# A change to a kernel

A Trainium2 kernel in raw Bass. Each change is traced through the code before it is run; then its result is given, and at the end why.

## The inputs

From the reference program:

~~~python
D_MODEL = 1024
BATCH = 1
SEQ = 256
DEPTH = 4
N_MIXERS = 3
N_LAYERS_A = (DEPTH + 2) // 3
N_LAYERS_B = (DEPTH + 1) // 3
N_LAYERS_C = DEPTH // 3
A_HEADS = 8
A_DK = 128
A_DV = 128
A_QK_W = A_HEADS * A_DK
A_V_W = A_HEADS * A_DV
A_CONV = 4
A_CHUNK = 64
A_IN_W = 2 * A_QK_W + 2 * A_V_W + 2 * A_HEADS
B_DH = 64
B_HEADS = D_MODEL // (2 * B_DH)
B_BLOCK = 128
REL_BUCKETS = 32
REL_MAX_DIST = 128
C_CHUNK = 128
C_HALF = 2 * D_MODEL
C_GROUPS = 8
C_GW = C_HALF // C_GROUPS
N_EXPERTS = 16
N_GROUPS = 4
EXPERTS_PER_GROUP = N_EXPERTS // N_GROUPS
TOP_K = 2
D_EXPERT = 512
DN_ALPHA = (2 * DEPTH) ** 0.25
DN_BETA = (8 * DEPTH) ** -0.25
EPS = 1e-5
kernel_name = "hybrid_deltanet_diffattn_gmlp_groupmoe"
_drawn_inputs = setup_inputs
def setup_inputs(seed: int = 0) -> dict:
    key = jax.random.key(seed)
    ks = iter(jax.random.split(key, 40))
    f32 = jnp.float32
    def nrm(shape, scale):
        return jax.random.normal(next(ks), shape, f32) * scale
    def gain(shape):
        return 1.0 + nrm(shape, 0.02)
    nA, nB, nC = N_LAYERS_A, N_LAYERS_B, N_LAYERS_C
    a_decay = jax.random.uniform(next(ks), (nA, A_HEADS), f32, 1.0, 16.0)
    dt = jnp.exp(jax.random.uniform(next(ks), (nA, A_HEADS), f32, math.log(1e-3), math.log(1e-1)))
    return {
        "x": nrm((BATCH, SEQ, D_MODEL), 1.0),
        "ln_mix_g": gain((DEPTH, D_MODEL)),
        "ln_mix_b": nrm((DEPTH, D_MODEL), 0.02),
        "ln_ffn_g": gain((DEPTH, D_MODEL)),
        "ln_ffn_b": nrm((DEPTH, D_MODEL), 0.02),
        "a_w_in": nrm((nA, D_MODEL, A_IN_W), D_MODEL ** -0.5),
        "a_conv": nrm((nA, A_CONV, 2 * A_QK_W + A_V_W), A_CONV ** -0.5),
        "a_a_log": jnp.log(a_decay),
        "a_dt_bias": dt + jnp.log(-jnp.expm1(-dt)),
        "a_norm_g": gain((nA, A_DV)),
        "a_w_out": nrm((nA, A_V_W, D_MODEL), A_V_W ** -0.5 * DN_BETA),
        "b_w_in": nrm((nB, D_MODEL, 3 * D_MODEL), D_MODEL ** -0.5),
        "b_lambda": nrm((nB, 4, B_DH), 0.1),
        "b_norm_g": gain((nB, 2 * B_DH)),
        "b_w_out": nrm((nB, D_MODEL, D_MODEL), D_MODEL ** -0.5 * DN_BETA),
        "rel_bias": nrm((REL_BUCKETS, B_HEADS), 0.2),
        "c_w_in": nrm((nC, D_MODEL, 2 * C_HALF), D_MODEL ** -0.5),
        "c_ln_g": gain((nC, C_HALF)),
        "c_ln_b": nrm((nC, C_HALF), 0.02),
        "c_w_s": nrm((nC, C_GROUPS, C_CHUNK, C_CHUNK), C_CHUNK ** -0.5),
        "c_b_s": gain((nC, C_GROUPS, C_CHUNK)),
        "c_w_out": nrm((nC, C_HALF, D_MODEL), C_HALF ** -0.5 * DN_BETA),
        "w_router": nrm((D_MODEL, N_EXPERTS), D_MODEL ** -0.5),
        "router_bias": nrm((N_EXPERTS,), 0.01),
        "e_w1": nrm((DEPTH, N_EXPERTS, D_MODEL, D_EXPERT), D_MODEL ** -0.5),
        "e_w3": nrm((DEPTH, N_EXPERTS, D_MODEL, D_EXPERT), D_MODEL ** -0.5),
        "e_w2": nrm((DEPTH, N_EXPERTS, D_EXPERT, D_MODEL), D_EXPERT ** -0.5 * DN_BETA),
    }
def setup_inputs(seed=0):
    import zlib
    import numpy as np
    out = dict(_drawn_inputs(seed))
    spreads = {}
    factors = {'a_norm_g': 2.977, 'b_norm_g': 3.091, 'c_ln_g': 21.365, 'c_ln_b': 46.419, 'c_b_s': 14.085}
    for name, (base, spread) in spreads.items():
        noise = np.random.default_rng([zlib.crc32(name.encode()), seed]).standard_normal(out[name].shape)
        drawn = base * np.exp(spread * noise) if base else spread * noise
        out[name] = __import__('jax').numpy.asarray(drawn.astype(out[name].dtype))
    for name, factor in factors.items():
        out[name] = (out[name] * factor).astype(out[name].dtype)
    return out
~~~

## The kernel

This version passes the check below. Parts that the changes do not touch are left out, as marked.

~~~python
import math
from contextlib import ExitStack
import concourse.bass as bass
from concourse import mybir
F32 = mybir.dt.float32
ACT = mybir.ActivationFunctionType
ALU = mybir.AluOpType
AX = mybir.AxisListType.X
P = 128
D = 1024
SEQ = 256
TT = SEQ // P
KC = D // P
# ... lines 14 to 16 left out
E = 16
# ... lines 18 to 20 left out
UNIT = 4096
# ... lines 22 to 26 left out
CAP = 64
# ... lines 28 to 47 left out
class Turns:
# ... lines 49 to 51 left out
    def take(self, bank, *key):
        self.at[key] = (bank, self.count[bank])
        self.count[bank] += 1
    def loop(self, key, per_pass, passes):
        self.at[key] = list(self.count)
        self.count = [c + n * passes for c, n in zip(self.count, per_pass)]
def plan(kinds, with_moe, w):
    turns, units = Turns(), []
    def unit(src, last):
        units.append((src, last))
# ... lines 62 to 73 left out
    for i, kind in enumerate(kinds):
# ... lines 75 to 112 left out
        elif kind == 1:
            win = w["b_w_in"][j]
            for u in range(4):
                for c in range(4 * u, 4 * u + 4):
                    turns.take(c % 4, "qkT", i, c)
                    if 4 <= c < 10:
                        turns.take(4 + c % 4, "flip", i, c - 4)
                unit(win[:, u * 512:(u + 1) * 512].rearrange("(k p) n -> p k n", p=P), ("qkT", i, 4 * u + 3))
            for nh in range(2):
                u = 4 + nh
                unit(win[:, u * 512:(u + 1) * 512].rearrange("(k p) n -> p k n", p=P), ("v", i, TT - 1, nh))
            for g in range(2):
                for m in range(2):
                    turns.take(2 * g + m, "lg", i, g, m)
            for h in range(HEADS):
                if h < 4:
                    turns.take(4 + h % 2, "v", i, h % 2, h // 2)
                if h + 2 < HEADS:
                    for m in range(2):
                        turns.take(2 * (h % 2) + m, "lg", i, h + 2, m)
                turns.take(4 + h % 2, "pT", i, h)
                if h:
                    turns.take(6 + (h - 1) % 2, "ob", i, h - 1)
            turns.take(7, "ob", i, HEADS - 1)
            heads_out(i, w["b_w_out"][j])
        else:
            win, wout = w["c_w_in"][j], w["c_w_out"][j]
            for u in (4, 5, 6, 7, 0, 1, 2, 3):
                for tt in range(TT):
                    turns.take(2 + (2 * u + tt) % 4, "z", i, u, tt)
                if u == 7:
                    for g in range(2):
                        turns.take(g, "wsT", i, g)
                unit(win[:, u * 512:(u + 1) * 512].rearrange("(k p) n -> p k n", p=P), ("z", i, u, TT - 1))
            for tt in range(TT):
                for g in range(4):
                    turns.take(g, "mix", i, tt, g)
            for g in range(8):
                turns.take(g % 4, "uT", i, g)
            for nh in range(2):
                for tt in range(TT):
                    turns.take(4 + 2 * tt + nh, "y", i, tt, nh)
                for kh in range(2):
                    unit(wout[kh * 1024:(kh + 1) * 1024, nh * 512:(nh + 1) * 512].rearrange("(k p) n -> p k n", p=P),
                         ("y", i, TT - 1, nh))
        for k in range(KC):
            turns.take(k, "ht", 2 * i + 1, k)
        if with_moe:
            turns.take(2, "rtq", i)
            turns.take(0, "rt", i)
            turns.take(1, "rank", i)
            for n in range(2):
                turns.take(n, "first", i, n)
            for k in range(KC):
                turns.take(CG_BANKS[k], "cg", i, k)
            turns.loop(("moe", i), PAIR_TURNS, E // 2)
            units.append(("moe", i))
        if i < len(kinds) - 1:
            for k in range(KC):
# ... lines 172 to 177 stand in the diff
    free = [(s, None) for s in range(SLOTS)]
# ... lines 179 to 185 stand in the diff
    for src, last in units:
        if not isinstance(src, str):
            put(n, src, *free.pop(0))
            free.append((where[n][0], last))
            n += 1
            continue
        i = last
        waiting = use_order()
        for slot, after in free + [(EARLY, None), (LATE, None)]:
            put((i,) + waiting.pop(0), None, slot, after)
        free = []
        for p in range(E // 2):
            for step, part in enumerate(((0, 1), (2, 3), None, (4,), (5,))):
                if part is None:
                    freed = [(HALVES, ("gathered", i))] if p == 0 else []
                else:
                    freed = [(where[i, p, q][0], ("moe", i, p, step + (step < 2))) for q in part]
                for slot, after in freed:
                    if waiting:
                        put((i,) + waiting.pop(0), None, slot, after)
                    elif slot < SLOTS:
                        free.append((slot, after))
    return loads, where
def trunk(nc, w, out, kinds=ALL_KINDS, with_moe=True):
    at, units = plan(kinds, with_moe, w)
    loads, where = place_units(units)
    n_layers = len(kinds)
    with ExitStack() as ctx:
        def sb(name, shape):
            return ctx.enter_context(nc.sbuf_tensor(name, shape, F32))
        def sem(name):
            return ctx.enter_context(nc.semaphore(name))
        ring = [sb(f"ring{s}", [P, 8, 512]) for s in range(SLOTS)]
        early_slot = sb("early_slot", [P, UNIT])
        H = sb("H", [P, TT, D])
        HT = sb("HT", [P, KC, SEQ])
        gB = sb("gB", [P, D])
        bB = sb("bB", [P, D])
        K_ = sb("consts_sb", [P, C_SB])
        ident = K_[:, C_ID:C_ID + P]
        neg_mask = K_[:, C_NEG:C_NEG + CHUNK]
        ident_chunk = K_[:, C_IDC:C_IDC + CHUNK]
        cum = K_[:, C_CUM:C_CUM + P]
        blk = K_[:, C_BLK:C_BLK + P]
        tri = K_[:, C_TRI:C_TRI + P]
        slot_no = K_[:, C_SLOT:C_SLOT + Q]
        fold = K_[:, C_FOLD:C_FOLD + E]
        chunk_base = K_[:, C_CHUNK:C_SB]
        onehot = bB[0:REL_BUCKETS + 1, 0:TOEP]
        work = sb("work", [P, 18432])
        pieces = [[r[:, :, :].rearrange("p a b -> p (a b)")] for r in ring]
        pieces += [[early_slot[:, :]], [work[:, 14336:18432]], [work[:, 0:2048], HT[:, :, :].rearrange("p a b -> p (a b)")]]
        def blocks_of(slot, n):
            return [x[:, c * (UNIT // n):(c + 1) * (UNIT // n)] for x in pieces[slot] for c in range(n // len(pieces[slot]))]
        lnrows = gB[2 * 32:, 0:P]
        mixrows = work[0:2 * DEPTH, 17408:18432]
        lncols = sb("lncols", [P, P])
        convrows = gB[0:96, P:3 * P].rearrange("p (a b) -> p a b", a=2)
# ... lines 244 to 268 left out
        before = sb("before", [P, 2, 8 + E])
# ... lines 270 to 285 left out
        Tig = Y
        kd = [EGB, Ktok[0]]
        cv = [work[:, 9216 + 256 * n:9472 + 256 * n] for n in range(4)]
        sq = [work[:, 10240 + 512 * n:10752 + 512 * n] for n in range(2)]
        lnr = [work[:, 11264 + 512 * n:11776 + 512 * n] for n in range(2)]
        O = vT
        OT = Vtok
        def half(x, hg):
            return x[:, 4 * hg:4 * hg + 4, :]
        def flat(x, hg):
            return x[:, 4 * hg:4 * hg + 4, :].rearrange("p a b -> p (a b)")
        def level(lv):
            return K_[:, C_LV + lv * CHUNK:C_LV + (lv + 1) * CHUNK]
        def rows_of(c):
            return slice(CHUNK * c, CHUNK * c + CHUNK)
        def wide(ps):
            return ps.rearrange("p (a b) -> p a b", b=P)
        def chunked(ps):
            return ps.rearrange("p (a b) -> p a b", b=CHUNK)
        bq, bk = view(0, HEADS, SEQ), view(2048, HEADS, SEQ)
        TB = work[:, 8192:8192 + HEADS * TOEP].rearrange("p (h k) -> p h k", h=HEADS)
        TBr = work[:, 15360:18432]
        flip = work[:, 15104:15232]
        L = [work[:, 11264 + 768 * n:11264 + 768 * n + 768].rearrange("p (m k) -> p m k", m=2) for n in range(2)]
        PA = [work[:, 12800 + 384 * n:12800 + 384 * n + 384] for n in range(2)]
        PT = [work[:, 13568 + 384 * n:13568 + 384 * n + 384] for n in range(2)]
        bO = view(14336, HEADS, SEQ)
        Vb = view(6144, TT, D)
        bOT = view(4096, HEADS, SEQ)
        u_ = view(0, TT, 2048)
        v_ = view(4096, TT, 2048)
        gC, bC = work[:, 8192:10240], work[:, 10240:12288]
        ws = view(12288, HEADS, P)
        wsT = view(13312, HEADS, P)
        uT = view(4096, 16, SEQ)
        logitT = work[:, 6144:6144 + SEQ]
        rateT = work[:, 7168:7168 + SEQ]
        selb = work[:, 2304:2560]
        iota2 = K_[:, C_IOTA:C_IOTA + 2 * CAP]
        XH = view(0, TT, D)
        rt = view(8192, 8, TT * E)
        rg = view(8448, 8, TT * GROUPS)
        pairs = work[:, 8704:9216]
        sel, selgT = view(2048, TT, 2 * CAP), work[:, 2560:2816]
        x_ = view(2816, KC, 2 * CAP)
        sil = [work[:, 3840:4352], work[:, 6784:7296]]
        h_ = [work[:, 4352:4864], work[:, 7296:7808]]
        hT = [view(4864, 4, CAP), view(7808, 4, CAP)]
        y_ = work[:, 5120:6144]
        m_sel, m_x = view(6144, TT, Q), view(6208, KC, Q)
        m_place = view(6464, TT, PASSES * (E + 2))
        m_sil, m_turned = [work[:, 8704 + 512 * n:9216 + 512 * n] for n in range(2)]
        m_y, m_selg = gB[:, 0:512], gB[:, 512:512 + TT * 2 * CAP].rearrange("p (a b) -> p a b", a=TT)
        m_h = bB[:, 0:512]
        xc = view(9728, KC, XC)
        xr = [y_] + [work[:, 9728 + 2 * XC + c * D:9728 + 2 * XC + (c + 1) * D] for c in range(3)]
        bank = [ctx.enter_context(nc.psum_tensor(f"bank{b}", [P, 512], F32)) for b in range(8)]
        filled = [sem(f"filled{b}") for b in range(8)]
        drained = [sem(f"drained{b}") for b in range(8)]
        slot_in = [sem(f"slot_in{s}") for s in range(SLOTS + 3)]
        params_in = sem("params_in")
        masks_in = sem("masks_in")
        ident_in = sem("ident_in")
        rows_for_cols = sem("rows_for_cols")
        x_ready = [sem(f"x_ready{tt}") for tt in range(TT)]
        first_in = [sem(f"first_in{c}") for c in range(4)]
        rows_in = sem("rows_in")
        rows_scaled = sem("rows_scaled")
        rel_out = sem("rel_out")
        toep_in = sem("toep_in")
        cpar_in = sem("cpar_in")
        consts_set = sem("consts_set")
        var_ready = sem("var_ready")
        rstd_ready = sem("rstd_ready")
        xhat_ready = sem("xhat_ready")
        h_ready = sem("h_ready")
        mask_ready = sem("mask_ready")
        sel_ready = sem("sel_ready")
        spread_set = sem("spread_set")
        spots_ready = sem("spots_ready")
        rows_out = sem("rows_out")
        rows_back = sem("rows_back")
        selb_step = sem("selb_step")
        silu_h = sem("silu_h")
        x_scaled = sem("x_scaled")
        x_moved = sem("x_moved")
        baton = sem("baton")
        weights_read = sem("weights_read")
        tap_ready = sem("tap_ready")
        silu_qkv = sem("silu_qkv")
        squares = sem("squares")
        rnorm = sem("rnorm")
        qk_normed = sem("qk_normed")
        ab_exp = sem("ab_exp")
        ab_mid = sem("ab_mid")
        gcol_ready = sem("gcol_ready")
        gexp = sem("gexp")
        gate_ready = sem("gate_ready")
        egb_ready = sem("egb_ready")
        decay = sem("decay")
        qdec = sem("qdec")
        masked = sem("masked")
        x_first = sem("x_first")
        x_turned = sem("x_turned")
        head_squares = sem("head_squares")
        head_gains = sem("head_gains")
        inv_done = sem("inv_done")
        kd_ready = sem("kd_ready")
        s_scaled = sem("s_scaled")
        scaled_rows = sem("scaled_rows")
        tig_ready = sem("tig_ready")
        state_read = sem("state_read")
        vnew_ready = sem("vnew_ready")
        ss_ready = sem("ss_ready")
        rms_ready = sem("rms_ready")
        o_ready = sem("o_ready")
        lam_dot = sem("lam_dot")
        lam_exp = sem("lam_exp")
        nmax = sem("nmax")
        probs = sem("probs")
        pa_ready = sem("pa_ready")
        v_ln = sem("v_ln")
        out_done = sem("out_done")
        v_chain = sem("v_chain")
        a_chain = sem("a_chain")
        p_chain = sem("p_chain")
        class Chain:
            def __init__(self, eng, s):
                self.eng, self.s, self.n = eng, s, 0
            def then(self, ins):
                ins.then_inc(self.s, 1)
                self.n += 1
            def wait(self):
                self.eng.wait_ge(self.s, self.n)
            def link(self, ins):
                self.then(ins)
                self.wait()
        def wait_data(eng, *key):
            b, n = at[key]
            eng.wait_ge(filled[b], n + 1)
            return bank[b]
        def wait_copy(eng, *key):
            b, n = at[key]
            eng.wait_ge(drained[b], n + 1)
        def reads(j, tt, c, hg):
            return 6 * j + 2 * (2 * tt + c - 1) + hg + 1
        def emptied(ins, *key):
            ins.then_inc(drained[at[key][0]], 1)
        choice_rows = nc.dram_tensor("choice_rows", [2 * SEQ, D], F32, kind="Internal").ap()
        scratch = nc.dram_tensor("toeplitz_rows", [HEADS, TOEP], F32, kind="Internal").ap()
        lnp = {1: ("ln_mix_g", "ln_mix_b"), 0: ("ln_ffn_g", "ln_ffn_b")}
        block = ctx.enter_context(nc.Block())
        @block.sync
        def _(sp):
            def load(s, src):
                sp.dma_start(ring[s][:, :, :], src).then_inc(slot_in[s], 16)
            def load_expert(s, i, p, q, skip=()):
                if q < 4:
                    e, m = p * 2 + q // 2, 4 * (q % 2)
                    flat_slot = [x[:, c * 2048:(c + 1) * 2048] for x in pieces[s] for c in range(2 // len(pieces[s]))]
# ... lines 446 to 453 stand in the diff
                    m = src.shape[1]
                    sp.dma_start(piece.rearrange("p (m n) -> p m n", m=m), src).then_inc(slot_in[s], 16)
            def release(last):
                if last[0] == "moe":
                    _, i, p, step = last
                    if p and step == 1:
                        sp.wait_ge(filled[4], at[("moe", i)][4] + p)
                    elif (p, step) == (E // 2 - 1, STEPS):
                        sp.wait_ge(filled[4], at[("moe", i)][4] + E // 2)
                    else:
                        sp.wait_ge(weights_read, p * STEPS + ((STEPS * (E // 2) - 1) * i + step))
                elif last[0] == "gathered":
                    b, n = at[("cg", last[1], KC - 1)]
                    sp.wait_ge(filled[b], n + 1)
                    sp.wait_ge(h_ready, 4 * last[1] + 4)
                else:
                    b, n = at[last]
                    sp.wait_ge(filled[b], n + 1)
            for tt in range(TT):
                sp.dma_start(H[:, tt, :], w["x"][0, tt * P:(tt + 1) * P, :]).then_inc(x_ready[tt], 16)
            brought = 0
            halves_key = {key[0]: key for key, src, slot, after in loads if slot == HALVES and after[0] == "gathered"}
            for key, src, slot, after in loads:
                if key == 1:
                    sp.wait_ge(rows_for_cols, N_ROWS)
                if after is not None and after[0] == "moe" and after[1] == brought:
                    sp.wait_ge(rows_out, 16 * 2 * TT * (brought + 1))
                    for c in range(4):
                        sp.dma_start(xr[c], choice_rows[c * P:(c + 1) * P, :]).then_inc(rows_back, 16)
                    brought += 1
                if after is not None:
                    release(after)
                elif slot == LATE:
                    b, n = at["y", key[0], TT - 1, 1]
                    sp.wait_ge(filled[b], n + 1)
                if src is None and slot == HALVES and after[0] == "gathered":
                    load_expert(slot, *key, (1,))
                elif src is None:
                    load_expert(slot, *key)
                    if slot == LATE and after is None:
                        b, n = at["rtq", key[0]]
                        sp.wait_ge(filled[b], n + 1)
                        load_expert(HALVES, *halves_key[key[0]], (0,))
                elif key == 0:
                    for c in range(4):
                        cs = slice(c * P, (c + 1) * P)
                        sp.dma_start(ring[slot][:, :, cs], src[:, :, cs]).then_inc(first_in[c], 16)
                else:
                    load(slot, src)
            for tt in range(TT):
                sp.wait_ge(h_ready, 2 * (2 * n_layers - (0 if with_moe else n_layers)) + tt + 1)
                sp.dma_start(out[0, tt * P:(tt + 1) * P, :], H[:, tt, :]).then_inc(out_done, 16)
            sp.wait_ge(out_done, 16 * TT)
        phases = []
        for i in range(n_layers):
            phases.append((2 * i + 1, 1, i))
            if with_moe:
                phases.append((2 * i + 2, 0, i))
        last_phase = phases[-1][0]
        def bcast(src, n):
            return bass.AP(tensor=src.tensor, offset=src.offset, ap=[[0, P], [1, n]])
        @block.gpsimd
        def _(pool):
# ... lines 517 to 558 left out
            def delta(i, j):
# ... lines 560 to 575 left out
                def mask(tt, lv):
                    for hg in range(2):
                        if lv > 2:
                            wait_data(pool, "Y", i, tt, lv - 2, hg)
                        elif tt:
# ... lines 581 to 608 left out
            for i, kind in enumerate(kinds):
# ... lines 610 to 616 left out
        def _(act):
# ... lines 618 to 621 left out
            for n, name in enumerate(("ln_mix_g", "ln_mix_b")):
                rows.append((mixrows[DEPTH * n:DEPTH * n + DEPTH, :], w[name]))
            for n, name in enumerate(("ln_ffn_g", "ln_ffn_b")):
# ... lines 625 to 655 left out
            def ln_rstd(parts=1):
                nonlocal rsq
                ahead(ACT.Sqrt)
                for n in range(parts):
                    ts = slice(n, n + 1) if parts == TT else slice(0, TT)
# ... lines 661 to 670 left out
            def delta(i, j, nn):
# ... lines 672 to 725 left out
                for tt in range(TT):
# ... lines 727 to 736 left out
                    for hg in range(2):
                        for key, dst in (("Ktok", Ktok), ("Vtok", Vtok)):
                            ps = wait_data(act, key, i, tt, hg)
                            emptied(a(half(dst[tt], hg), wide(ps[:, :]), ACT.Copy), key, i, tt, hg)
# ... lines 741 to 853 left out
            def experts(i):
# ... lines 855 to 859 left out
                def pair(it, lead):
                    more = GATHER_STEPS if lead else 0
                    counted = [act.value_load(counts[0:1, bass.ds(it * 2 + j, 1)], min_val=0, max_val=SEQ) for j in range(2)]
                    def turned(j):
                        b = 2 + j
                        act.wait_ge(filled[b], it * 3 + (first[b] + 2))
                        a(hT[j], bank[b][:, SEQ:].rearrange("p (m c) -> p m c", m=4), ACT.Copy).then_inc(drained[b], 1)
                    for j in range(2):
                        b = 2 + j
                        if j and not lead:
                            turned(0)
                        act.wait_ge(filled[b], it * 3 + (first[b] + 1))
# ... lines 872 to 883 left out
                    for j in range(2):
                        if lead or j:
                            turned(j)
                        if lead and j == 0:
# ... lines 888 to 893 left out
                    for j in range(2):
                        b = 2 + j
                        act.wait_ge(filled[b], it * 3 + (first[b] + 3))
# ... lines 897 to 900 left out
                with act.Fori(1, E // 2) as it:
                    pair(it, False)
# ... lines 903 to 906 left out
            for i, kind in enumerate(kinds):
# ... lines 908 to 911 left out
                elif kind == 1:
# ... lines 913 to 932 left out
        def _(dve):
# ... lines 934 to 966 left out
            def normalise(phase, tt):
                for kh in range(2):
# ... lines 969 to 973 left out
                    elif tt:
# ... lines 975 to 1012 left out
            def add_mixed(i, out_T):
                for tt in range(TT):
                    for nh in range(2):
# ... lines 1016 to 1020 left out
                        if out_T is not None and (tt, nh) == (0, 0):
# ... lines 1022 to 1274 left out
            def experts(i, nres):
# ... lines 1276 to 1342 left out
                def pair(it, lead):
                    more = GATHER_STEPS if lead else 0
                    counted = [dve.value_load(counts[0:1, bass.ds(it * 2 + j, 1)], min_val=0, max_val=SEQ) for j in range(2)]
                    def over_sel(it, j, n):
                        b0 = dve.snap(steps_done)
                        dve.wait_ge(baton, b0)
                        for tt in range(TT):
                            at_n = m_place[:, tt, bass.ds(n * (E + 2) + (it * 2 + j), 1)]
                            ins = v.tensor_scalar(m_selg[:, tt, :].rearrange("p (a b) -> p a b", b=Q), iota2[:, 0:Q].unsqueeze(1).to_broadcast([P, 4, Q]), at_n, gates[:, tt, bass.ds(it * 2 + j, 1)], ALU.is_equal, ALU.mult)
                            if lead:
                                ins = v.tensor_scalar(m_sel[:, tt, :], iota2[:, 0:Q], at_n, None, ALU.is_equal)
                        if not lead:
                            start = dve.value_load(starts[0:1, bass.ds(it * 2 + j, 1)], min_val=0, max_val=2 * SEQ - CAP)
                            ins = v.tensor_copy(m_x, xc[:, :, bass.ds(nc.s_assert_le(start + (n * Q + Q), 2 * SEQ), Q)])
                        ins.then_inc(baton, 1)
                    def move_x(j):
                        start = dve.value_load(starts[0:1, bass.ds(it * 2 + (2 + j), 1)], min_val=0, max_val=2 * SEQ)
                        v.tensor_copy(x_[:, :, CAP * j:CAP * (j + 1)], xc[:, :, bass.ds(start, CAP)]).then_inc(x_moved, 1)
                    def scatter_side():
                        steps = dve.snap(steps_done)
                        dve.wait_ge(baton, steps)
                        if not lead:
                            scattered(it - 1)
                        blocks = TT * P // Q
                        at_b = [spread[:, q, bass.ds(it * blocks, blocks)].unsqueeze(2).to_broadcast([P, blocks, Q]) for q in range(2)]
                        b3 = selb.rearrange("p (n c) -> p n c", c=Q)
                        v.tensor_tensor(b3, slot_no.unsqueeze(1).to_broadcast([P, blocks, Q]), at_b[0], ALU.is_equal).then_inc(selb_step, 1)
                        dve.wait_ge(selb_step, it * 2 + (E * i + 1))
                        v.tensor_tensor(b3, b3, at_b[1], ALU.mult).then_inc(selb_step, 1)
                        dve.wait_ge(selb_step, it * 2 + (E * i + 2))
                        v.transpose(selgT, selb).then_inc(sel_ready, 1)
                    for j in range(2):
                        b = 2 + j
                        if j and not lead:
                            scatter_side()
                        if not (lead and j == 0):
                            with dve.If(counted[j] > CAP):
                                over_sel(it, j, 1)
                        dve.wait_ge(silu_h, it * 2 + (E * i + j + 1))
                        v.tensor_tensor(by_m(h_[j]), bank[b][CAP:, :], sil[j][CAP:, :], ALU.mult).then_inc(drained[b], 1)
                        if lead and j == 0:
                            update_h()
                            with dve.If(counted[j] > CAP):
                                over_sel(it, j, 1)
                        if not lead:
                            move_x(j)
                        with dve.If(counted[j] > CAP):
                            with dve.Fori(1, PASSES) as n:
                                with dve.If(counted[j] > n * Q + Q):
                                    with dve.If(n > 1):
                                        over_sel(it, j, n)
                                    b0 = dve.snap(steps_done)
                                    if lead:
# ... lines 1396 to 1407 left out
                    if lead:
# ... lines 1409 to 1420 left out
                    if lead:
                        scatter_side()
                pair(0, True)
                with dve.Fori(1, E // 2) as it:
                    pair(it, False)
# ... lines 1426 to 1441 left out
            for i, kind in enumerate(kinds):
# ... lines 1443 to 1447 left out
                elif kind == 1:
# ... lines 1449 to 1476 left out
        def _(pe):
            mm, tr = nc.tensor.matmul, nc.tensor.transpose
            unit_n = 0
            def fill(*key):
                b, n = at[key]
# ... lines 1482 to 1484 left out
            def done(ins, *key):
                ins.then_inc(filled[at[key][0]], 1)
            def next_unit():
                nonlocal unit_n
                s, times = where[unit_n]
                if unit_n:
                    pe.wait_ge(slot_in[s], 16 * (times - (s == where[0][0])))
                unit_n += 1
                return ring[s]
            def ht_chunks(phase):
                if phase and phase % 2 == 0:
                    i = phase // 2 - 1
                    for tt, ks in ((0, range(6)), (1, range(6)), (0, (6, 7)), (1, (6, 7))):
                        for k in ks:
# ... lines 1499 to 1501 left out
                            elif k % 4 == 0:
# ... lines 1503 to 1519 left out
            def rows(dst, wt, n, phase=None):
                for k in range(KC):
                    if phase is not None:
# ... lines 1523 to 1525 left out
            def toks(dst, wt, tt, phase=None):
                for k in range(KC):
                    if phase is not None:
# ... lines 1529 to 1552 left out
            def delta(i, j, nn):
# ... lines 1554 to 1590 left out
                def prologue(tt, between):
# ... lines 1592 to 1598 left out
                    for key, right in (("kk", kT), ("qk", qT)):
                        ps = fill(key, i, tt)
# ... lines 1601 to 1604 left out
                        done(ins, key, i, tt)
                    pe.wait_ge(silu_qkv, 18 * j + 18)
                    for hg in range(2):
                        if hg:
                            between()
                        for key, src in (("Ktok", kT), ("Vtok", vT)):
                            ps = fill(key, i, tt, hg)
                            for h in range(4 * hg, 4 * hg + 4):
                                ins = tr(ps[:, (h % 4) * P:(h % 4 + 1) * P], src[:, h, ts], ident)
                            done(ins, key, i, tt, hg)
# ... lines 1615 to 1805 left out
            def experts(i):
# ... lines 1807 to 1823 left out
                def gather(g):
                    for k in range(4):
                        for tt in range(TT):
                            ins = mm(bank[g][:, k * 2 * CAP:(k + 1) * 2 * CAP], XH[:, tt, (4 * g + k) * P:(4 * g + k + 1) * P], sel[:, tt, :],
                                     start=tt == 0, stop=tt == TT - 1)
                            head = ins if k + tt == 0 else head
                    return head, ins
                def up(b, x, w1, w3, second_weights, later=None, then=None):
                    for k in range(KC):
                        if k == KC // 2:
                            second_weights()
                        if later is not None and k == then[0]:
                            later(*then[1:])
                        for lo, wt in ((0, w1), (CAP, w3)):
                            ins = mm(bank[b][lo:lo + CAP, :], x[:, k, :], wt[k], start=k == 0, stop=k == KC - 1, skip_group_check=True)
                            head = ins if k + lo == 0 else head
                    return head, ins
                def turn(b, h):
                    for m in range(4):
                        c = SEQ + m * CAP
                        ins = tr(bank[b][:, c:c + CAP], h[CAP:, m * P:(m + 1) * P], ident[CAP:, CAP:])
                        head = ins if m == 0 else head
                    return head, ins
# ... lines 1847 to 1860 left out
                def narrow_down(b, w2):
                    h = m_turned[:, SEQ:SEQ + P].rearrange("p (m c) -> p m c", m=4)
                    for m in range(4):
                        for nh in range(2):
                            g = 2 * nh + m % 2
                            ins = mm(bank[b][Q * g:Q * (g + 1), :], h[:, m, :], w2[m][:, nh * 512:(nh + 1) * 512],
                                     start=m < 2, stop=m >= 2, skip_group_check=True)
                    return ins
                def down(b, h, w2, ms=range(4)):
                    for m in ms:
                        for nh in range(2):
                            ins = mm(bank[b][nh * CAP:(nh + 1) * CAP, :], h[:, m, :], w2[m][:, nh * 512:(nh + 1) * 512],
                                     start=m == 0, stop=m == 3, skip_group_check=True)
                            head = ins if (m, nh) == (ms[0], 0) else head
                    return head, ins
                first = at[("moe", i)]
                ready = (E // 2 + 1) * i
                pe.wait_ge(sel_ready, ready + 1)
                for g in range(2):
                    fill("first", i, g)
                    done(gather(g)[1], "first", i, g)
                wait_copy(pe, "rank", i)
                def bring_h(tt):
                    for nh in range(2):
                        b = 4 + 2 * tt + nh
                        pe.wait_ge(drained[b], E // 2 - 1 + first[b])
                        mm(bank[b][:, :], ident, H[:, tt, nh * 512:(nh + 1) * 512], start=True, stop=False, skip_group_check=True)
                def scatter(s, last_wait=None, onto_h=()):
                    steps = pe.snap(steps_done)
                    pe.wait_ge(baton, steps)
                    pe.wait_ge(sel_ready, s + (ready + 2))
                    for b in (2, 3):
                        pe.wait_ge(drained[b], s * 3 + (first[b] + 3))
                    for tt in range(TT):
                        for nh in range(2):
                            b = 4 + 2 * tt + nh
                            pe.wait_ge(drained[b], s + first[b])
                            if b == 7 and last_wait is not None:
                                last_wait(3, 1)
                            mm(bank[b][:, :], selgT[:, tt * P:(tt + 1) * P], y_[:, nh * 512:(nh + 1) * 512], start=tt not in onto_h, stop=True,
                               skip_group_check=tt in onto_h).then_inc(filled[b], 1)
                def compact():
                    steps = pe.snap(steps_done)
                    pe.wait_ge(baton, steps)
                    pe.wait_ge(rows_back, 64 * (i + 1))
                    for k in range(KC):
                        ps = fill("cg", i, k)
                        for c in range(4):
                            ins = tr(ps[:, c * P:(c + 1) * P], xr[c][:, k * P:(k + 1) * P], ident)
                        done(ins, "cg", i, k)
                def pair(it, lead):
                    more = GATHER_STEPS if lead else 0
                    counted = [pe.value_load(counts[0:1, bass.ds(it * 2 + j, 1)], min_val=0, max_val=SEQ) for j in range(2)]
                    def free(b, n):
                        pe.wait_ge(drained[b], it * PAIR_TURNS[b] + (first[b] + n))
                    def pass_free(b, j):
                        if j and not lead:
                            pe.wait_ge(drained[b], it + first[b])
                        elif lead:
                            pe.wait_ge(drained[b], at[("cg", i, b - 4)][1])
                        else:
# ... lines 1922 to 1931 stand in the diff
                        return halves[0][0:4] + halves[1][0:4], halves[0][4:8] + halves[1][4:8]
                    if lead:
                        wait_copy(pe, "first", i, 0)
                    for j in range(2):
                        weights(2 * j)
                        w1, w3 = up_blocks(j)
                        def second_weights():
                            weights(2 * j + 1)
                        free(2 + j, 0)
                        if not lead:
                            pe.wait_ge(x_moved, it * 2 + (E * i + j - 1))
                        if j and lead:
                            head, tail = up(2 + j, x_[:, :, CAP:], w1, w3, second_weights, free, (KC - 1, 2, 1))
                        elif j:
                            head, tail = up(2 + j, x_[:, :, CAP:], w1, w3, second_weights)
                        elif lead:
                            head, tail = up(2 + j, x_[:, :, 0:CAP], w1, w3, second_weights, second_half, (KC // 2,))
                        else:
                            head, tail = up(2 + j, x_[:, :, 0:CAP], w1, w3, second_weights)
                        if j or not lead:
                            head.then_inc(weights_read, 1)
                        tail.then_inc(filled[2 + j], 1)
                        with pe.If(counted[j] > CAP):
                            with pe.Fori(1, PASSES) as n:
                                with pe.If(counted[j] > n * Q + Q):
                                    b0 = pe.snap(steps_done)
                                    for b in range(4, 8):
                                        pass_free(b, j)
                                    pe.wait_ge(baton, b0 + 1)
                                    if lead:
                                        for k in range(KC):
                                            for tt in range(TT):
                                                ins = mm(bank[4][:, k * Q:(k + 1) * Q], XH[:, tt, k * P:(k + 1) * P], m_sel[:, tt, :], start=tt == 0, stop=tt == TT - 1)
                                        ins.then_inc(baton, 1)
                                        pe.wait_ge(baton, b0 + 4)
                                    narrow_up(5, m_x, w1, w3).then_inc(baton, 1)
                                    pe.wait_ge(baton, b0 + (more + 4))
                                    narrow_turn(6).then_inc(baton, 1)
                                    pe.wait_ge(baton, b0 + (more + 6))
                                    w2 = weights(4 + j)
                                    narrow_down(7, w2).then_inc(baton, 1)
                                    pe.wait_ge(baton, b0 + (more + 8))
                                    for tt in range(TT):
                                        for nh in range(2):
                                            rr = slice(nh * CAP, (nh + 1) * CAP)
                                            ins = mm(bank[4 + 2 * tt + nh][:, :], m_turned[rr, tt * P:(tt + 1) * P], m_y[rr, :], start=True, stop=True)
                                    ins.then_inc(baton, 1)
                                    pe.reg_add(steps_done, steps_done, PASS_STEPS + more)
                        if j == 0 and not lead:
                            scatter(it - 1, lambda b, n: free(2, 1))
                            turn(2, h_[0])[1].then_inc(filled[2], 1)
                    if lead:
                        head, tail = turn(2, h_[0])
                        head.then_inc(weights_read, 1)
                        tail.then_inc(filled[2], 1)
                        compact()
# ... lines 1988 to 1996 stand in the diff
                            free(3, 1)
                            turn(3, h_[1])[1].then_inc(filled[3], 1)
                            tail = down(2, hT[0], w2, (2, 3))[1]
                        if j or not lead:
                            head.then_inc(weights_read, 1)
# ... lines 2002 to 2008 stand in the diff
            pe.wait_ge(ident_in, 16)
            ht_chunks(0)
            pe.wait_ge(rows_for_cols, N_ROWS)
            pe.wait_ge(consts_set, 5)
            ps = fill("cols")
            tr(ps[:, 64:P], lnrows[:, :], ident[64:, 64:])
            for k in range(KC):
                tr(ps[:, 400 + 8 * k:408 + 8 * k], mixrows[:, k::KC], ident[0:2 * DEPTH, 0:2 * DEPTH])
            for j in range(2):
                tr(ps[:, P * (j + 1):P * (j + 1) + 96], convrows[:, j, :], ident[0:96, 0:96])
            done(tr(ps[:, 384:392], bsrow[:, :], ident[0:HEADS, 0:HEADS]), "cols")
            nn = 0
            for i, kind in enumerate(kinds):
                j = kinds[:i].count(kind)
                if kind == 0:
                    delta(i, j, nn)
                    nn += 1
                elif kind == 1:
                    attention(i, j)
                    heads = lambda h, tt: bO[:, h, tt * P:(tt + 1) * P]
                    turn_out(i, nn, 0, heads)
                    heads_out(i, nn, heads, lambda h, tt: bOT[:, h, tt * P:(tt + 1) * P])
                    nn += 1
                else:
                    gmlp(i, j)
                if 2 * i + 1 != last_phase:
                    ht_chunks(2 * i + 1)
                if with_moe:
                    experts(i)
                if i < n_layers - 1:
                    ht_chunks(2 * i + 2)
N_PARAMS = 16 * 14
N_ROWS = 16 * 7
def constants():
    import numpy as np
    c = np.zeros((P, C_ALL), np.float32)
    m, t = np.arange(P)[:, None], np.arange(P)[None, :]
    same = m // CHUNK == t // CHUNK
    c[:, C_ID:C_ID + P] = m == t
    row, col = m % CHUNK, np.arange(CHUNK)[None, :]
    c[:, C_NEG:C_NEG + CHUNK] = np.where(col >= row, 0.0, -BIG)
    for lv in range(LEVELS):
        b = 1 << lv
        c[:, C_LV + lv * CHUNK:C_LV + (lv + 1) * CHUNK] = (row // (2 * b) == col // (2 * b)) & (row // b % 2 == 0) & (col // b % 2 == 1)
    c[:, C_IDC:C_IDC + CHUNK] = row == col
    c[:, C_CUM:C_CUM + P] = same & (m <= t)
    c[:, C_BLK:C_BLK + P] = same
    c[:, C_TRI:C_TRI + P] = m <= t
    exact = REL_BUCKETS // 2
    n = 255 - np.arange(TOEP)
    large = exact + (np.log(np.maximum(n, 1).astype(np.float32) / np.float32(exact)) / np.float32(math.log(128 / exact))
                     * np.float32(REL_BUCKETS - exact)).astype(np.int32)
    bucket = np.where(n < 0, REL_BUCKETS, np.where(n < exact, np.maximum(n, 0), np.minimum(large, REL_BUCKETS - 1)))
    c[bucket, C_OH + np.arange(TOEP)] = 1.0
    c[:, C_FLIP:C_FLIP + P] = m + t == P - 1
    mine, other = np.arange(4)[:, None], np.arange(4)[None, :]
    c[:, C_CD:C_CD + E] = (other < mine).reshape(1, E)
# ... lines 2066 to 2087 left out
~~~

## The check

Each version is built for the chip and then run in the instruction-level simulator with its race detector on. The run must end, and the outputs must be finite and agree with the reference within bounds. A version can fail by a data race, a semaphore race, a deadlock, NaN or inf, wrong values, a read of memory that it has not written, or a refusal by the build. The simulator fills memory that was never written with NaN and refuses most reads of bytes that still belong to an earlier tile. The race detector takes semaphore waits and drains, with what follows from them, as order. Queue order serves between TensorE's matmuls and transposes, except in the row-tile case below; on another engine it does not order a compute instruction's write after an earlier compute instruction's read, whatever the distance. It also counts as data races, when nothing orders them, two engines on one PSUM bank and 32-partition quadrant, reads included; two matmuls from different row tiles of one tiling mode into one bank and quadrant; and two Pool instructions in which different Q7 cores both read or both write the same 16 partitions, the cores being counted from each operand's start partition. A wait on an engine's compute instruction covers its earlier compute instructions. Most reads of SBUF or PSUM bytes last written under another tensor's name are refused, padding included.

## Change 1, to the kernel above

~~~diff
--- before.py
+++ after.py
@@ -172,6 +172,7 @@
                 turns.take(k, "ht", 2 * i + 2, k)
     return turns.at, units
 EARLY, LATE, HALVES = SLOTS, SLOTS + 1, SLOTS + 2
+LAST_UNIT = (E // 2 - 1, 5)
 def use_order():
     return [(p, q) for p in range(E // 2) for q in range(6)]
 def place_units(units):
@@ -179,7 +180,7 @@
     times = [0] * (SLOTS + 3)
     loads, where = [], {}
     def put(key, src, slot, after):
-        times[slot] += 2 if src is None and (key[2] < 4 or slot == HALVES) else 1
+        times[slot] += 2 if src is None and (key[2] < 4 or slot == HALVES or key[1:] == LAST_UNIT) else 1
         where[key] = (slot, times[slot])
         loads.append((key, src, slot, after))
     n = 0
@@ -446,8 +447,10 @@
                     parts = [(flat_slot[n], w[name][i, e].rearrange("(p m) n -> p m n", p=P)[:, m:m + 4, :]) for n, name in enumerate(("e_w1", "e_w3"))]
                 else:
                     src = w["e_w2"][i, p * 2 + q % 2].rearrange("(p m) n -> p m n", p=P)
-                    share = 4 // len(pieces[s])
-                    parts = [(piece, src[:, c * share:(c + 1) * share, :]) for c, piece in enumerate(pieces[s])]
+                    n_parts = 2 if (p, q) == LAST_UNIT else len(pieces[s])
+                    share, size = 4 // n_parts, UNIT // n_parts
+                    n_own = n_parts // len(pieces[s])
+                    parts = [(pieces[s][c // n_own][:, c % n_own * size:(c % n_own + 1) * size], src[:, c * share:(c + 1) * share, :]) for c in range(n_parts)]
                 for c, (piece, src) in enumerate(parts):
                     if c in skip:
                         continue
@@ -1922,10 +1925,10 @@
                             pe.wait_ge(drained[b], it + (first[b] - 1))
                     def second_half():
                         wait_copy(pe, "first", i, 1)
-                    def weights(q):
+                    def weights(q, still_out=0):
                         slot, times = where[i, it, q]
                         times -= slot == where[0][0]
-                        pe.wait_ge(slot_in[slot], 16 * times)
+                        pe.wait_ge(slot_in[slot], 16 * (times - still_out))
                         return blocks_of(slot, 4 if q > 3 else KC)
                     def up_blocks(j):
                         halves = [blocks_of(where[i, it, 2 * j + n][0], KC) for n in range(2)]
@@ -1988,9 +1991,16 @@
                         free(3, 1)
                         turn(3, h_[1])[1].then_inc(filled[3], 1)
                     for j in range(2):
-                        w2 = weights(4 + j)
+                        last = (it, 4 + j) == LAST_UNIT
+                        if last:
+                            bring_h(1)
+                        w2 = weights(4 + j, int(last))
                         free(2 + j, 2)
-                        if j or lead:
+                        if last:
+                            head = down(3, hT[1], w2, (0, 1))[0]
+                            weights(5)
+                            tail = down(3, hT[1], w2, (2, 3))[1]
+                        elif j or lead:
                             head, tail = down(2 + j, hT[j], w2)
                         else:
                             head = down(2, hT[0], w2, (0, 1))[0]
@@ -2002,7 +2012,6 @@
                         tail.then_inc(filled[2 + j], 1)
                 for it in range(E // 2):
                     pair(it, it == 0)
-                bring_h(1)
                 scatter(E // 2 - 1, onto_h=(1,))
             steps_done = pe.alloc_register("steps_done_pe")
             pe.reg_mov(steps_done, 1)
~~~

### Trace

1. The diff, in order.
 - `LAST_UNIT = (7, 5)` is new. It names the `e_w2` unit of expert 15.
 - `put` adds 2 to `times[slot]` for that unit, where it added 1 in an ordinary slot.
 - `load_expert` cuts this unit into two DMAs of 2048 columns, both on `slot_in[s]`.
 - `weights(q, still_out=0)` waits for `16 * (times - still_out)`.
 - In the last `down`, `bring_h(1)` (banks 6 and 7, reading `H`) moves ahead of it. The first wait uses `still_out=1`, then `m` 0 and 1 run, then `weights(5)`, then `m` 2 and 3.
 - The old `bring_h(1)` after the pairs is removed.

2. Is the count in `put` consistent with the loads? For `(i, 7, 5)`, `key[1:]` equals `LAST_UNIT`, so `times` grows by 2. `load_expert` gives `n_parts = 2`, hence two `then_inc(slot_in[s], 16)`. If the unit were in `HALVES`, `times` grew by 2 already and `pieces` has two entries, so `n_own = 1`. Later loads in that slot build on the same total, and both the layer-0 correction and the ring waits use `times`. The totals agree.

3. Are the two pieces the right bytes? In an ordinary slot `len(pieces[s]) = 1`, `share = 2`, `size = 2048`, `n_own = 2`. Part 0 is `[0:2048]` with `src[:, 0:2, :]`, and part 1 is `[2048:4096]` with `src[:, 2:4, :]`. Each rearranges to `m=2`, 1024 wide. `blocks_of(slot, 4)` gives blocks of 1024 columns, so `m` 0 and 1 lie in part 0 and `m` 2 and 3 in part 1. For other units with q above 3, `n_parts = len(pieces[s])`, so `n_own = 1` and `size` is the piece width, which names the old source and destination. Shapes hold.

4. Can the moved `bring_h(1)` stop the kernel? At `it = 7` it waits for `drained[6]` and `drained[7]` at `7 + first[b]`. PE issued `scatter(6)` earlier in the same pair, after `up` for j = 0, and its matmuls increment `filled`. On DVE, `scatter_side()` at j = 1 calls `scattered(6)` ahead of the product that makes `h_[1]`. PE has already passed `free(3, 1)` for that product before `turn(3, h_[1])`. DVE therefore needs nothing from the later `down` to supply these drains. No cycle appears.

5. Does the early bank write disturb anything? `bring_h(1)` writes banks 6 and 7 with `start=True, stop=False`. The `down` that follows writes bank 3 only, so neither accumulation group clears the other's bits. `scatter(7, onto_h=(1,))` later adds into banks 6 and 7 with `start=False`. The matmul reads `H[:, 1, :]`, whose last regular update is tied to the same drains as before. The body of `scattered` is left out. For an overflow of expert 15, PE's last pass matmuls also write banks 6 and 7, and the drain wait was met before that pass. The old position had the same waits and no baton wait of its own. The pass-side DVE lines are left out, so nothing firm follows here.

6. Is the slot refilled safely in the next layer? The last unit is freed with `("moe", i, 7, 4)`. `release` tests `(p, step) == (E // 2 - 1, STEPS)`, with `STEPS` itself left out; if it is 4 the wait is on `filled[4]` at `first + 8`. The final scatter makes that increment after both halves of `down`, and matmuls finish in program order. The split leaves one `weights_read` increment, on `head` of the first half. The count of that semaphore does not change, and the final scatter still lies behind the second half.

7. Does the first wait prove that part 0 has landed? Let T be the final `times` for this slot. Before this unit the completed count is `16 * (T - 2)`. SP executes the loop over `parts` with no wait inside it: part 0 gets `then_inc(slot_in[s], 16)`, and part 1 gets `then_inc(slot_in[s], 16)` at once. PE waits for `16 * (T - 1)`.

8. With a concrete T = 10, the base is 128, part 0 can bring it to 144 and part 1 to 160. PE waits for 144. A DMA's 16 are made up of separate completions from its engines. Part 1's early engines can supply some of the 16 while a part 0 engine is still writing. The Trainium skill's page DMA: Bandwidth & Descriptors says two DMAs in flight that share one semaphore allow just this, and that completion is not FIFO per issuing engine. Even taken as whole increments of 16, either DMA may arrive first.

9. Could another line order them? The `release(after)` before the unit orders both DMAs after old readers of the slot, but not part 0 before part 1. Baton and drain waits on PE concern banks and vector work, not this load. The second `weights(5)` waits for `16 * T`, but only after `down(3, hT[1], w2, (0, 1))` is issued. Nothing closes it unless expert 15 overflows: that pass calls `weights(4 + j)`, which waits for `16 * T` first.

10. Do two-part loads elsewhere wait in the middle? For q below 4, `weights(2 * j)` waits for the full `16 * times`, covering both `e_w1` and `e_w3` parts. The `HALVES` loads are also awaited at their full total. The first unit is consumed in pieces, but each quarter has its own `first_in[c]`. The intermediate threshold with two DMAs outstanding is therefore new with this change.

11. Ranking: the wait at `16 * (T - 1)` can be met by different increments in the first MoE layer, when expert 15 does not overflow there. The same gap leaves matmuls for `m` 0 and 1 reading bytes that may not have landed, but the ambiguous wait comes first. The overflow question in step 5 is conditional and rests on unprinted lines. The forecast is a semaphore race on the slot holding the last unit.

Verdict before the run: it fails with a semaphore race (chance of passing: 8 in 100).

### Result

The version failed with a semaphore race.

~~~text
SemaphoreRace: PE (I-11420) waits for semaphore $117 slot_in1 >= 176, which can be met by SP (I-205) (incremented it to 176) and also by SP (I-206) (incremented it to 192): on hardware the wait may pass after either.
~~~

## Trying a fix

Steps 7 to 9 found it: PE's `slot_in1 >= 176` is the wait at `16 * (T - 1)` with T = 12, and SP's I-205 and I-206 are the two halves. The second half needs its own semaphore, which every full wait, the overflow pass included, must also read.

~~~diff
--- before.py
+++ after.py
@@ -181,5 +181,5 @@
     loads, where = [], {}
     def put(key, src, slot, after):
-        times[slot] += 2 if src is None and (key[2] < 4 or slot == HALVES or key[1:] == LAST_UNIT) else 1
+        times[slot] += 2 if src is None and key[1:] != LAST_UNIT and (key[2] < 4 or slot == HALVES) else 1
         where[key] = (slot, times[slot])
         loads.append((key, src, slot, after))
@@ -345,4 +345,5 @@
         drained = [sem(f"drained{b}") for b in range(8)]
         slot_in = [sem(f"slot_in{s}") for s in range(SLOTS + 3)]
+        last_half_in = sem("last_half_in")
         params_in = sem("params_in")
         masks_in = sem("masks_in")
@@ -456,5 +457,6 @@
                         continue
                     m = src.shape[1]
-                    sp.dma_start(piece.rearrange("p (m n) -> p m n", m=m), src).then_inc(slot_in[s], 16)
+                    landed = last_half_in if c and (p, q) == LAST_UNIT else slot_in[s]
+                    sp.dma_start(piece.rearrange("p (m n) -> p m n", m=m), src).then_inc(landed, 16)
             def release(last):
                 if last[0] == "moe":
@@ -1929,5 +1931,7 @@
                         slot, times = where[i, it, q]
                         times -= slot == where[0][0]
-                        pe.wait_ge(slot_in[slot], 16 * (times - still_out))
+                        pe.wait_ge(slot_in[slot], 16 * times)
+                        if (it, q) == LAST_UNIT and not still_out:
+                            pe.wait_ge(last_half_in, 16 * (i + 1))
                         return blocks_of(slot, 4 if q > 3 else KC)
                     def up_blocks(j):
~~~

Each wait now counts one outstanding DMA. `put` adds 1 for the last unit in any slot, matching its one `slot_in` increment. `last_half_in` gains 16 per layer, and the next layer's increment lies behind PE's wait through `release`. The overflow pass calls `weights` with the default, so it waits for both halves. Remaining risks are one more semaphore, left-out users of the counts, and a fault around the earlier `bring_h(1)` that the race hid. Chance of passing: 88 in 100.

The patched version passed the check.

The run confirms that a separate count for the second half removes the race; the patched version was not run on a chip. It cures the fault and keeps the early start on `m` 0 and 1, at the price of one semaphore. "Each wait now counts one outstanding DMA" is false: `weights(2 * j)` still awaits the `e_w1` and `e_w3` DMAs together, safely, at their full total. The `HALVES` arithmetic and overflow wait were not tested alone.

## Why change 1 failed

The deciding rule is in the Trainium skill's page DMA: Bandwidth & Descriptors: DMAs in flight on one semaphore mix their engine increments, and only the full total proves that all data landed. A chip could thus run the first half of `down` on bytes not yet landed: real harm, not only an objection of the checker. Before the change, an ordinary slot's `e_w2` unit came by one DMA, and PE waited for its full count.

The trace in hindsight. Steps 7 to 9 decided it. Step 8 used an assumed T = 10, and the argument holds for the real total as well. Step 6 rests on the unprinted `STEPS`, and step 5 on the unprinted body of `scattered` and the DVE pass lines. The patched version keeps the early `bring_h(1)`, so the checker does not object to it in the checked run. That settles nothing about a chip, and the overflow path of expert 15 is not shown to have run.

To carry over. When one load is split into several DMAs so that a consumer can start on the first piece, check that each piece awaited separately has its own semaphore, or that the increments of the later pieces are ordered after that wait or after the increments it counts. With several pieces in flight, a partial total on a shared semaphore does not say which piece landed.
